# A change to a kernel

A Trainium2 kernel in Tile. Each change is traced through the code before it is run; then its result is given, and at the end why.

## The inputs

From the reference program:

~~~python
D_MODEL = 2048
BATCH = 1
SEQ = 256
DEPTH = 1
HEAD_DIM = 128
A_HEADS = D_MODEL // (2 * HEAD_DIM)
A_WIDTH = A_HEADS * HEAD_DIM
DILATED_PAIRS = ((128, 1), (512, 4), (2048, 16))
BLK = 128
ROPE_THETA = 500000.0
A_ROT_DIM = HEAD_DIM // 4
B_HEADS = D_MODEL // (2 * HEAD_DIM)
MLA_Q_RANK = D_MODEL // 4
MLA_KV_RANK = D_MODEL // 4
MLA_NOPE = 128
MLA_ROPE = 64
MLA_V = 128
B_WIDTH = B_HEADS * MLA_V
MIX_WIDTH = A_WIDTH + B_WIDTH
IN_SPLITS = [A_WIDTH, 2 * A_WIDTH, 3 * A_WIDTH, 3 * A_WIDTH + MLA_Q_RANK,
             3 * A_WIDTH + MLA_Q_RANK + MLA_KV_RANK]
IN_COLS = 3 * A_WIDTH + MLA_Q_RANK + MLA_KV_RANK + MLA_ROPE
PEER_HEADS = 8
PEER_N_KEYS = 128
PEER_N_EXPERTS = PEER_N_KEYS ** 2
PEER_TOPK = 16
PEER_KEY_DIM = 256
PEER_CHUNK = 128
DN_ALPHA = (2 * DEPTH) ** 0.25
DN_BETA = (8 * DEPTH) ** -0.25
kernel_name = 'hybrid_dilated_mla_peer_block'
_first_inputs = setup_inputs
_narrow_inputs = setup_inputs
~~~

The reference program's inputs, by name, type and shape:

~~~text
x: float32 [1, 256, 2048]
c: float32 [1, 2048]
w_ada: float32 [1, 2048, 12288]
b_ada: float32 [1, 12288]
w_in: float32 [1, 2048, 4160]
g_q_lat: float32 [1, 512]
g_kv_lat: float32 [1, 512]
w_uq: float32 [1, 512, 1536]
w_uk: float32 [1, 512, 1024]
w_uv: float32 [1, 512, 1024]
g_out_a: float32 [1, 1024]
g_out_b: float32 [1, 1024]
w_o: float32 [1, 2048, 2048]
ln1_g: float32 [1, 2048]
ln1_b: float32 [1, 2048]
w_pq: float32 [1, 2048, 2048]
sub_key_1: float32 [1, 128, 128]
sub_key_2: float32 [1, 128, 128]
u_table: float32 [1, 16384, 2048]
v_table: float32 [1, 16384, 2048]
ln2_g: float32 [1, 2048]
ln2_b: float32 [1, 2048]
~~~

## The kernel

This version passes the check below. Parts that the changes do not touch are left out, as marked.

~~~python
import itertools
from contextlib import ExitStack
import numpy as np
import concourse.bass as bass
import concourse.tile as tile
from concourse import mybir
from concourse._compat import with_exitstack
F32 = mybir.dt.float32
F32R = mybir.dt.float32r
BF16 = mybir.dt.bfloat16
U32 = mybir.dt.uint32
AF = mybir.ActivationFunctionType
ALU = mybir.AluOpType
AX = mybir.AxisListType
PSUM = bass.MemoryType.PSUM
DRAM = bass.MemoryType.DRAM
P = 128
T = 256
D = 2048
KC = D // P
NKEY = 128
HEADS = 8
TOPK = 16
ALPHA = 2.0 ** 0.25
NEG = -1.0e30
LOWEST = -3.4e38
C_IDENT, C_IOTA = 0, 128
C_COSA, C_SINA, C_COSB, C_SINB = 256, 288, 320, 384
C_NEGA, C_CNT, C_NEGB = 448, 832, 1216
C_END = 1600
V_BADA, V_GQ, V_GKV, V_GOUT = 0, 96, 100, 104
V_C = 120
V_END = 136
F32_PIECES = (4, 3, 2, 3)
PULLS = (2, 1, 1, 3, 0, 1, 1, 1, 3, 1, 0, 1)
PULL_WO = (2, 3, 0, 1, 1, 1, 1, 1, 0, 0, 1, 2)
WO_ORDER = ((0, 2), (0, 3), (1, 2), (1, 3), (1, 1), (0, 0), (1, 0), (0, 1), (2, 0), (2, 1), (2, 2), (2, 3))
IN_ORDER = (
# ... lines 39 to 43 left out
LT_SLOT = (8, 4)
RAW_RING = (0, 1, 2)
PULL_PQ = (4, 4, 0, 0, 2, 0, 0, 5, 6, 0, 2, 0)
Q_FIRST = 2
EARLY = 10.4
LATE = 6
PULL_U = (2.32, 2.23, 1.88, 1.67, 1.83, 2.15, 2.15, 2.41, 2.57, 2.53, 2.28, 2.75, 2.72, 3.19, 2.79, 3.42)
SH1, SC1, G1, SH2, SC2, G2 = 0, 16, 32, 48, 64, 80
@with_exitstack
def tile_hybrid_peer_block(ctx: ExitStack, tc: tile.TileContext, a, out):
    nc = tc.nc
    base = ctx.enter_context(tc.tile_pool(name="base", bufs=1))
    stream = ctx.enter_context(tc.tile_pool(name="stream", bufs=2))
    dram = ctx.enter_context(tc.tile_pool(name="dram", bufs=1, space=DRAM))
    psum = ctx.enter_context(tc.tile_pool(name="psum", bufs=2, space=PSUM))
    def bank(tag, name):
        return psum.tile([P, 512], F32, tag=tag, name=name, bufs=4 if tag == "mm" else 2)
    def banks8(name):
        return [bank(("mm", "mm", "mm", "mm", "tr", "tr", "sm", "sm")[i], f"{name}{i}") for i in range(8)]
    def bcast_row(dst, src_row):
        n = dst.shape[-1]
        nc.sync.dma_start(dst, bass.AP(tensor=src_row.tensor, offset=src_row.offset, ap=[[0, P], [1, n]]))
    def load_piece(src, name, pool=None):
        raw = (pool or stream).tile([P, 4, 512], F32, tag="raw", name=f"raw_{name}", bufs=1 if pool else 3)
        nc.sync.dma_start(raw, src)
        return raw
    ready = {}
    def prepare(src, name):
        ready[name] = piece(src, name)
    def piece(src, name, pool=None):
        if name in ready:
            return ready.pop(name)
        raw = load_piece(src, name, pool)
        parts = []
        for j in range(2):
            hi = stream.tile([P, 2, 512], F32R, tag="hi", name=f"hi_{name}_{j}", bufs=4)
            nc.scalar.copy(hi, raw[:, 2 * j:2 * j + 2, :])
            lo = stream.tile([P, 2, 512], F32R, tag="lo", name=f"lo_{name}_{j}", bufs=4)
            nc.vector.tensor_sub(lo, raw[:, 2 * j:2 * j + 2, :], hi.bitcast(F32))
            parts.append((hi, lo))
        return parts
    def natural_mm(pss, src, k0, name, first, last):
        for j, (hi, lo) in enumerate(piece(src, name)):
            for th in range(2):
                ts = slice(th * P, (th + 1) * P)
                for i in range(2):
                    k = k0 + 2 * j + i
                    mm3(pss[th], act_hi[:, k, ts], act_lo[:, k, ts], hi[:, i, :], lo[:, i, :],
                        start=first and j == 0 and i == 0, stop=last and j == 1 and i == 1)
    def transposed_mm(pss, src, k0, name, first, last):
        for j, (hi, lo) in enumerate(piece(src, name)):
            for e in range(4):
                es = slice(e * P, (e + 1) * P)
                for i in range(2):
                    k = k0 + 2 * j + i
                    mm3(pss[e], hi[:, i, es], lo[:, i, es], act_hi[:, k, :], act_lo[:, k, :],
                        start=first and j == 0 and i == 0, stop=last[e] and j == 1 and i == 1)
    def stacked_mm(pss, src, k0, name, first, last):
        for j, (hi, lo) in enumerate(piece(src, name)):
            hi, lo = (w.rearrange("p a (b n) -> p (a b) n", n=2 * P) for w in (hi, lo))
            for e in range(2):
                es = slice(e * P, (e + 1) * P)
                for i in range(4):
                    k = k0 + 4 * j + i
                    nc.tensor.matmul(pss[e], hi[:, i, es], act[:, k], start=first and j == 0 and i == 0, stop=False)
                    nc.tensor.matmul(pss[e][:, 1], lo[:, i, es], act_hi[:, k, :], start=False,
                                     stop=last and j == 1 and i == 3)
    def mm3(o, sh, sl, mh, ml, start, stop):
        nc.tensor.matmul(o, sh, mh, start=start, stop=False)
        nc.tensor.matmul(o, sh, ml, start=False, stop=False)
        nc.tensor.matmul(o, sl, mh, start=False, stop=stop)
    def natural_f32(pss, src, act, name):
        raw = stream.tile([P, 4, 512], F32, tag="raw", name=f"raw_{name}", bufs=3)
        nc.sync.dma_start(raw, src)
        for th in range(2):
            for i in range(4):
                nc.tensor.matmul(pss[th], act[:, i, th * P:(th + 1) * P], raw[:, i, :], start=i == 0, stop=i == 3)
    def transposed_f32(pss, src, act, name):
        raw = stream.tile([P, 4, 512], F32, tag="raw", name=f"raw_{name}", bufs=3)
        nc.sync.dma_start(raw, src)
        for e in range(4):
            for i in range(4):
                nc.tensor.matmul(pss[e][:, :T], raw[:, i, e * P:(e + 1) * P], act[:, i, :], start=i == 0, stop=i == 3)
    def split(hi, lo, src):
        nc.scalar.copy(hi, src)
        nc.vector.tensor_sub(lo, src, hi.bitcast(F32))
    uid = [0]
    last_rstd = [None]
    def rstd_of(pool, var, n, eps):
        uid[0] += 1
        ve = pool.tile([P, n], F32, tag=f"rs_ve{n}", name=f"rs_ve{uid[0]}", bufs=1)
        nc.vector.tensor_scalar(ve, var, eps, None, op0=ALU.add)
        r = pool.tile([P, n], F32, tag=f"rs_r{n}", name=f"rs_r{uid[0]}", bufs=4)
        nc.scalar.activation(r, ve, AF.Sqrt)
        nc.vector.reciprocal(r, r)
        t = pool.tile([P, n], F32, tag=f"rs_t{n}", name=f"rs_t{uid[0]}", bufs=1)
# ... lines 140 to 144 left out
    def ln_stats(pool, src, eps=1e-5):
        uid[0] += 1
        st = pool.tile([P, 4, 6], F32, tag="ln_st", name=f"ln_st{uid[0]}", bufs=2)
        for i in range(4):
            nc.vector.bn_stats(st[:, i, :], src[:, i * 512:(i + 1) * 512])
        mv = pool.tile([P, 2], F32, tag="ln_mv", name=f"ln_mv{uid[0]}", bufs=2)
        nc.vector.bn_aggr(mv, st)
        return mv, rstd_of(pool, mv[:, 1:2], 1, eps)
    def normalise(dst, src, mv, r):
        nc.vector.tensor_scalar(dst, src, mv[:, 0:1], r, op0=ALU.subtract, op1=ALU.mult)
    ident = base.tile([P, P], F32, name="ident")
    cols = base.tile([P, V_END], F32, name="cols")
    cb = base.tile([P, D], F32, name="cb")
    ones = base.tile([P, P], F32, tag="iota", name="ones")
    nc.vector.memset(ones, 1.0)
    modc = base.tile([P, 96], F32, name="modc")
    modh = base.tile([P, 96], F32, name="modh")
    act = base.tile([P, KC, 2, T], F32R, tag="act", name="act")
    act_hi, act_lo = act[:, :, 0, :], act[:, :, 1, :]
    x1_d = dram.tile([2, P, D], F32, name="x1_d")
    g_d = dram.tile([16, P, NKEY, 16], F32, name="g_d")
    row_d = dram.tile([D], F32, name="row_d")
    def ada(pool, tag, bufs, j):
        w = pool.tile([P, D], F32, tag=tag, name=f"ada{j}", bufs=bufs).rearrange("p (z n) -> p z n", z=2)
        nc.sync.dma_start(w, a["w_ada"][j].rearrange("p (z n) -> p z n", z=2))
        for z in range(2):
            nc.vector.scalar_tensor_tensor(w[:, z, :], w[:, z, :], 1.0, cb[:, z * 1024:(z + 1) * 1024], op0=ALU.mult,
                                           op1=ALU.mult, accum_out=(modc, modh)[z][:, j:j + 1])
    def ada_bias(j0, n):
        one = 1.0 if (SC1 <= j0 < G1 or SC2 <= j0 < G2) else 0.0
        m = modc[:, j0:j0 + n]
        nc.vector.tensor_add(m, m, modh[:, j0:j0 + n])
        nc.vector.scalar_tensor_tensor(m, m, one, cols[:, j0:j0 + n], op0=ALU.add, op1=ALU.add)
    def spread_row(pool, col0, dst):
        ps = bank("sm", "spread")
        nc.tensor.transpose(ps[:16, :P], modc[:, col0:col0 + 16], ident)
        rowt = pool.tile([16, P], F32, name="rowt")
        nc.scalar.copy(rowt, ps[:16, :P])
        nc.sync.dma_start(row_d.rearrange("(c p) -> c p", p=P), rowt)
        bcast_row(dst, row_d)
    def spread_cols(dst, src, name):
        for g in range(4):
            ps = bank("tr", f"{name}_ps{g}")
            for i in range(4):
                dg = stream.tile([P, 2, 512], F32, tag="lo", name=f"{name}_dg{g}_{i}", bufs=4)[:, 0, :P]
                nc.vector.tensor_scalar(dg, ident, src[:, 4 * g + i:4 * g + i + 1], None, op0=ALU.mult)
                nc.tensor.matmul(ps[:, i * P:(i + 1) * P], ones, dg, start=True, stop=True)
            nc.scalar.copy(dst[:, g * 512:(g + 1) * 512], ps)
    def scale_rows(dst, src, r):
        nc.scalar.activation(dst, src, AF.Identity, scale=r)
    with tc.tile_pool(name="front", bufs=1) as front:
        def ada_rest():
            for j in range(G1, SH2):
                ada(front, "ada", 2, j)
                yield
            ada_bias(G1, 16)
            for kg in range(4):
                for i in range(4):
                    for j0 in (SH2, SC2):
                        ada(front, "ada", 2, j0 + 4 * kg + i)
                        yield
                for j0 in (SH2, SC2):
                    ada_bias(j0 + 4 * kg, 4)
        rest = ada_rest()
        def ada_pull(n):
            for _ in range(n):
                next(rest, None)
        pss = {}
        def w_o_piece(step):
            n, kg = WO_ORDER[step]
            order = [k for m, k in WO_ORDER if m == n]
            if kg == order[0]:
                pss[n] = [bank("mm", f"wo_ps{n}_{th}") for th in range(2)]
            natural_mm(pss[n], a["w_o"][n, kg], 4 * kg, f"wo{n}_{kg}", kg == order[0], kg == order[3])
            if 4 <= step < 11:
                n, kg = WO_ORDER[step + 1]
                prepare(a["w_o"][n, kg], f"wo{n}_{kg}")
        with tc.tile_pool(name="mix", bufs=1) as mix, ExitStack() as attn_pool:
            proj = mix.tile([P, 2, 4096], F32, name="proj")
            xnT = mix.tile([P, KC, T], F32, tag="b16", name="xnT")
            xn = []
            nc.sync.dma_start(cols, a["cols"])
            nc.sync.dma_start(ident, a["consts"][:, C_IDENT:C_IDENT + P])
            for th in range(2):
                xt = mix.tile([P, D], F32, tag=f"xt{th}", name=f"xn{th}")
                nc.sync.dma_start(xt, a["x"][th])
                xn.append(xt)
            nc.scalar.activation(cols[:, V_C:V_C + KC], cols[:, V_C:V_C + KC], AF.Silu)
            spread_cols(cb, cols[:, V_C:V_C + KC], "c")
            for th in range(2):
                mv, r = ln_stats(mix, xn[th])
                normalise(xn[th], xn[th], mv, r)
                for g in range(4):
                    ps = bank("tr", f"xnT_ps{th}_{g}")
                    for i in range(4):
                        dc = 4 * g + i
                        nc.tensor.transpose(ps[:, i * P:(i + 1) * P], xn[th][:, dc * P:(dc + 1) * P], ident)
                    nc.scalar.copy(xnT[:, 4 * g:4 * g + 4, th * P:(th + 1) * P], ps.rearrange("p (c t) -> p c t", c=4))
            def modulate(kg, h, kw, half):
                hs = slice(2 * half, 2 * half + 2)
                ks = slice(4 * kg + 2 * half, 4 * kg + 2 * half + 2)
                for j0 in (SH1, SC1):
                    ada_bias(j0 + 4 * kg + 2 * half, 2)
                for i in range(2 * half, 2 * half + 2):
                    dc = 4 * kg + i
                    nc.scalar.activation(h[:, i, :], xnT[:, dc, :], AF.Identity, bias=modc[:, SH1 + dc:SH1 + dc + 1],
                                         scale=modc[:, SC1 + dc:SC1 + dc + 1])
                split(act_hi[:, ks, :], act_lo[:, ks, :], h[:, hs, :])
                for i in range(2 * half, 2 * half + 2):
                    for th in range(2):
                        nc.tensor.matmul(kr_ps[th][:, :64], h[:, i, th * P:(th + 1) * P], kw[:, i, :],
                                         start=(kg == 0 and i == 0), stop=(kg == 3 and i == 3))
            kr_ps = [bank("sm", f"kr_ps{th}") for th in range(2)]
            def w_in_pieces(kg, ns, act):
                pss = [[bank("mm" if z < 2 else "tr", f"win_ps{kg}_{n}_{th}") for th in range(2)]
                       for z, n in enumerate(ns)]
                srcs = []
                for n in ns:
                    if (kg, n) in first:
                        srcs.append(first[kg, n])
                        continue
                    pool = RAW_RING[(8 * kg + n) % len(RAW_RING)] if kg < 3 else 0
                    pool = (None, early_a, early_b)[pool]
                    load = load_piece if n < F32_PIECES[kg] else piece
                    srcs.append(load(a["w_in"][kg, n], f"win{kg}_{n}", pool))
                for half in range(2):
                    for n, ps, src in zip(ns, pss, srcs):
                        for th in range(2):
                            ts = slice(th * P, (th + 1) * P)
                            for i in range(2 * half, 2 * half + 2):
                                if n < F32_PIECES[kg]:
                                    nc.tensor.matmul(ps[th], act[:, i, ts], src[:, i, :], start=i == 0, stop=i == 3)
                                else:
                                    hi, lo = src[half]
                                    k = 4 * kg + i
                                    mm3(ps[th], act_hi[:, k, ts], act_lo[:, k, ts], hi[:, i % 2, :], lo[:, i % 2, :],
                                        start=i == 0, stop=i == 3)
                for n, ps in zip(ns, pss):
                    for th in range(2):
                        dst = proj[:, th, n * 512:(n + 1) * 512]
                        if kg == 0:
                            nc.scalar.copy(dst, ps[th])
                        else:
                            nc.vector.tensor_add(dst, dst, ps[th])
            first = {}
            def ada_in(kg, m):
                j = (SH1, SC1)[m % 2] + 4 * kg + m // 2
                where = (m // 2 % 2) if kg else (0, 2, 1, 0)[m // 2]
                if where == 0:
                    return ada(front, "ada", 2, j)
                if where == 1:
                    return ada(mix, f"xt{m % 2}", 1, j)
                return ada((early_a, early_b)[m % 2], "raw", 1, j)
            def group_start(kg):
                h = mix.tile([P, 4, T], F32, tag="hmod", name=f"hmod{kg}")
                kw = mix.tile([P, 4, 64], F32, tag="kw", name=f"kw{kg}")
                nc.sync.dma_start(kw, a["w_kr"][kg])
                for half in range(2):
                    modulate(kg, h, kw, half)
                return h
            early_pools = ExitStack()
            early_a = early_pools.enter_context(tc.tile_pool(name="early_a", bufs=1))
            early_b = early_pools.enter_context(tc.tile_pool(name="early_b", bufs=1))
            for m in range(4):
                ada_in(0, m)
            for n in range(2):
                first[0, n] = load_piece(a["w_in"][0, n], f"win0_{n}")
            for m in range(4, 8):
                ada_in(0, m)
            for kg in range(3):
                h = group_start(kg)
                m = 0
                for ns in IN_ORDER[kg]:
                    w_in_pieces(kg, ns, h)
                    while m < ns[-1] + 1:
                        ada_in(kg + 1, m)
                        m += 1
            early_pools.close()
            hmod3 = group_start(3)
            attn = attn_pool.enter_context(tc.tile_pool(name="attn", bufs=1))
            cst = mix.tile([P, C_END - C_COSA], F32, name="cst")
            def cc(off, n):
                return cst[:, off - C_COSA:off - C_COSA + n]
            def t384(tag, name):
                return attn.tile([P, 384], F32, tag=tag, name=name, bufs=2)
            def rope(view, nh, half, c_cos, c_sin, name):
                x1 = view[:, :, :, 0:half]
                x2 = view[:, :, :, half:2 * half]
                cos = cc(c_cos, 2 * half).rearrange("p (t f) -> p t f", t=2).unsqueeze(2)
                sin = cc(c_sin, 2 * half).rearrange("p (t f) -> p t f", t=2).unsqueeze(2)
                cos = cos.broadcast_to([P, 2, nh, half])
                sin = sin.broadcast_to([P, 2, nh, half])
                tmp = []
                for j, tag in enumerate(("sm", "e", "pt")):
                    t = t384(tag, f"rope_{name}{j}")
                    tmp.append(t[:, :2 * nh * half].rearrange("p (t h f) -> p t h f", t=2, h=nh))
# ... lines 341 to 346 left out
            def attend(qk_mm, scale, neg, cnt, v, o_cols, name):
# ... lines 348 to 350 left out
                mx = mix.tile([P, 4], F32, tag="mx", name=f"mx_{name}", bufs=2)
# ... lines 352 to 378 left out
            def head_t(src_cols, name, tag):
                ps = bank("tr", f"hT_{name}")
                for i in range(2):
                    for th in range(2):
                        c0 = src_cols + i * P
                        nc.tensor.transpose(ps[:, (2 * i + th) * P:(2 * i + th + 1) * P], proj[:, th, c0:c0 + P], ident)
                t = attn.tile([P, 2, T], F32, tag=tag, name=f"hT_{name}", bufs=2)
                nc.scalar.copy(t, ps.rearrange("p (h t) -> p h t", h=2))
                return t
            def row_norm(c0, n, name):
                ms = mix.tile([P, 2], F32, tag="ms", name=f"ms_{name}", bufs=2)
                for th in range(2):
                    nc.scalar.activation(junk[:, :n], proj[:, th, c0:c0 + n], AF.Square, accum_out=ms[:, th:th + 1])
                nc.vector.tensor_scalar(ms, ms, 1.0 / n, None, op0=ALU.mult)
                r = rstd_of(mix, ms, 2, 1e-6)
                done = last_rstd[0]
                for th in range(2):
                    if n == 1024 and th == 0:
                        nc.vector.tensor_scalar(proj[:, th, c0:c0 + n], proj[:, th, c0:c0 + n], r[:, th:th + 1], None,
                                                op0=ALU.mult)
                    else:
                        scale_rows(proj[:, th, c0:c0 + n], proj[:, th, c0:c0 + n], r[:, th:th + 1])
                return done
            def to_cols(lt, c0, gcol, name):
                for g in range(2):
                    ps = bank("tr", f"{name}_ps{g}")
                    for i in range(2):
                        for th in range(2):
                            c = c0 + (2 * g + i) * P
                            nc.tensor.transpose(ps[:, (2 * i + th) * P:(2 * i + th + 1) * P], proj[:, th, c:c + P],
                                                ident)
                    for i in range(2):
                        c = 2 * g + i
                        nc.scalar.activation(lt[:, c, :], ps[:, 2 * i * P:(2 * i + 2) * P], AF.Identity,
                                             scale=cols[:, gcol + c:gcol + c + 1])
            def to_operand(c0, slot, gcol, name):
                to_cols(lt_kv, c0, gcol, name)
                split(act_hi[:, slot:slot + 4, :], act_lo[:, slot:slot + 4, :], lt_kv)
            def natural(src, act, dst, name):
                pss = [bank("mm", f"{name}_ps{th}") for th in range(2)]
                if name in LAT_F32:
                    natural_f32(pss, src, act, name)
                else:
                    natural_mm(pss, src, LT_SLOT[act is lt_kv], name, True, True)
                for th in range(2):
                    nc.scalar.copy(dst[:, th, :], pss[th])
            def transposed(src, act, dst, name):
                pss = [bank("mm", f"{name}_ps{e}") for e in range(4)]
                if name in LAT_F32:
                    transposed_f32(pss, src, act, name)
                else:
                    transposed_mm([ps[:, :T] for ps in pss], src, LT_SLOT[act is lt_kv], name, True, [True] * 4)
                for e in range(4):
                    nc.scalar.copy(dst[:, e, :], pss[e][:, :T])
            xa = mix.tile([P, D], F32, tag="xt0", name="vb")
            vb = xa.rearrange("p (t n) -> p t n", t=2)
            xb = mix.tile([P, D], F32, tag="xt1", name="qr_lt")
# ... lines 436 to 438 left out
            qk4 = mix.tile([P, KC, T], F32, tag="b16", name="qk4")
            qn, kn, qrT, lt_q = (qk4[:, 4 * j:4 * j + 4, :] for j in range(4))
            def latents():
                w_in_pieces(3, (6, 7), hmod3)
                ada_pull(PULLS[0])
                krd = mix.tile([P, 2, 2, 64], F32, tag="kw", name="krd")
                for th in range(2):
                    nc.scalar.copy(krd[:, th, 0, :], kr_ps[th][:, :64])
                nc.sync.dma_start(cst, a["consts"][:, C_COSA:])
                for n in (0, 2, 4):
                    w_in_pieces(3, (n,), hmod3)
                    ada_pull(PULLS[1])
                rope(krd[:, :, 0:1, :], 1, 32, C_COSB, C_SINB, "kr")
                nc.vector.tensor_copy(krd[:, :, 1, :], krd[:, :, 0, :])
                ps = bank("tr", "krT_ps")
                for th in range(2):
                    nc.tensor.transpose(ps[:, th * P:(th + 1) * P], krd[:, th].rearrange("p j e -> p (j e)"), ident)
                krT = attn.tile([P, T], F32, name="krT")
                nc.scalar.copy(krT, ps[:, :T])
                for c0, gcol, lt, name in ((3072, V_GQ, lt_q, "q"), (3584, V_GKV, lt_kv, "kv")):
                    row_norm(c0, 512, name)
                    to_cols(lt, c0, gcol, f"lt_{name}")
                    slot = LT_SLOT[lt is lt_kv]
                    split(act_hi[:, slot:slot + 4, :], act_lo[:, slot:slot + 4, :], lt)
                return krT
            def heads_a_in(hp):
                return head_t(hp * 256, f"q{hp}", "qT"), head_t(1024 + hp * 256, f"k{hp}", "kT")
            def heads_a(hp, qkT=None):
                qT, kT = qkT or heads_a_in(hp)
                for i in range(2):
                    h = 2 * hp + i
                    def qk(ps):
                        nc.tensor.matmul(ps[:, 0:128], qT[:, i, 0:128], kT[:, i, 0:128], start=True, stop=True)
                        nc.tensor.matmul(ps[:, 128:384], qT[:, i, 128:256], kT[:, i, :], start=True, stop=True)
                    attend(qk, 128.0 ** -0.5, cc(C_NEGA, 384), cc(C_CNT, 384),
                           lambda kb: proj[:, kb, 2048 + h * P:2048 + (h + 1) * P],
                           slice(h * P, (h + 1) * P), f"a{h}")
            def heads_b(h):
                i = h % 4
                def qk(ps):
                    rs = slice(64 * (h % 2), 64 * (h % 2) + 64)
                    nc.tensor.matmul(ps[:, 0:128], qn[:, i, 0:128], kn[:, i, 0:128], start=True, stop=False)
                    nc.tensor.matmul(ps[:, 0:128], qrT[rs, h // 2, 0:128], krT[rs, 0:128], start=False, stop=True)
                    nc.tensor.matmul(ps[:, 128:384], qn[:, i, 128:256], kn[:, i, :], start=True, stop=False)
                    nc.tensor.matmul(ps[:, 128:384], qrT[rs, h // 2, 128:256], krT[rs, :], start=False, stop=True)
                attend(qk, 192.0 ** -0.5, cc(C_NEGB, 384), None, lambda kb: vb[:, kb, h * P:(h + 1) * P],
                       slice(1024 + h * P, 1024 + (h + 1) * P), f"b{h}")
            def rope_a(n):
                rope(proj[:, :, n * 512:(n + 1) * 512].rearrange("p t (h e) -> p t h e", h=4), 4, 16,
                     C_COSA, C_SINA, f"a{n}")
# ... lines 489 to 540 left out
        with tc.tile_pool(name="res", bufs=1) as res:
            r1 = res.tile([P, 2, D], F32, name="r1")
            for th in range(2):
                nc.sync.dma_start(r1[:, th, :], a["x"][th])
            g1b = res.tile([P, D], F32, name="g1b")
            spread_cols(g1b, modc[:, G1:G1 + KC], "g1")
            lng = res.tile([P, D], F32, name="lng")
            lnb = res.tile([P, D], F32, name="lnb")
            st1 = res.tile([P, 2, 4, 6], F32, name="st1")
            st2 = res.tile([P, 2, 4, 6], F32, name="st2")
            def residual(n, th, ps):
                cs = slice(n * 512, (n + 1) * 512)
                tmp = res.tile([P, 512], F32, tag="wo_t", name=f"wo_t{n}_{th}", bufs=2)
                nc.vector.tensor_mul(tmp, ps, g1b[:, cs])
                nc.vector.scalar_tensor_tensor(r1[:, th, cs], r1[:, th, cs], ALPHA, tmp, op0=ALU.mult, op1=ALU.add)
                nc.vector.bn_stats(st1[:, th, n, :], r1[:, th, cs])
# ... lines 557 to 567 left out
            kept = [res.tile([P, 4, 2, 512], F32R, tag=f"kept{j}", name=f"kept{j}") for j in range(2)]
            parts = []
            for kg in range(4):
                raw = stream.tile([P, 4, 512], F32, tag="raw", name=f"raw_wo3_{kg}", bufs=3)
                nc.sync.dma_start(raw, a["w_o"][3, kg])
                for j in range(2):
                    if kg < 2:
                        hi, lo = kept[kg][:, 2 * j], kept[kg][:, 2 * j + 1]
                    else:
                        hi = stream.tile([P, 2, 512], F32R, tag="hi", name=f"hi_wo3_{kg}_{j}", bufs=4)
                        lo = stream.tile([P, 2, 512], F32R, tag="lo", name=f"lo_wo3_{kg}_{j}", bufs=4)
                    split(hi, lo, raw[:, 2 * j:2 * j + 2, :])
                    parts.append((hi, lo))
            def last_columns(th):
                ps = bank("mm", f"wo_ps3_{th}")
                ts = slice(th * P, (th + 1) * P)
                for k in range(KC):
                    hi, lo = parts[k // 2]
                    mm3(ps, act_hi[:, k, ts], act_lo[:, k, ts], hi[:, k % 2, :], lo[:, k % 2, :], start=k == 0,
                        stop=k == KC - 1)
                residual(3, th, ps)
            chain = []
            def norm_of(st, name):
                mv = res.tile([P, 2], F32, tag="mv", name=f"mv_{name}", bufs=4)
                nc.vector.bn_aggr(mv, st)
                r = rstd_of(res, mv[:, 1:2], 1, 1e-5)
                nm = res.tile([P, 1], F32, tag="nm", name=f"nm_{name}", bufs=4)
                chain.append(nc.vector.tensor_scalar(nm, mv[:, 0:1], r, -1.0, op0=ALU.mult, op1=ALU.mult))
                return mv, r, nm
            def affine(th):
                last_columns(th)
                mv, r, _ = norm_of(st1[:, th], f"r1_{th}")
                for n in range(4):
                    xc = r1[:, th, n * 512:(n + 1) * 512]
                    cs = slice(n * 512, (n + 1) * 512)
                    nc.vector.scalar_tensor_tensor(xc, xc, mv[:, 0:1], lng[:, cs], op0=ALU.subtract, op1=ALU.mult)
                    nc.vector.scalar_tensor_tensor(xc, xc, r, lnb[:, cs], op0=ALU.mult, op1=ALU.add)
                    nc.vector.bn_stats(st2[:, th, n, :], xc)
                nc.sync.dma_start(x1_d[th], r1[:, th])
                return norm_of(st2[:, th], f"x1_{th}")
            xT = res.tile([P, KC, T], F32, tag="kept0", name="xT")
            def to_xT(th, r, nm):
                ts = slice(th * P, (th + 1) * P)
                for n in range(4):
                    xc2 = res.tile([P, 512], F32, tag="xc2", name=f"xc2_{th}_{n}", bufs=3)
                    nc.scalar.activation(xc2, r1[:, th, n * 512:(n + 1) * 512], AF.Identity, bias=nm, scale=r)
                    ps = bank("tr", f"h2_ps{th}_{n}")
                    for i in range(4):
                        nc.tensor.transpose(ps[:, i * P:(i + 1) * P], xc2[:, i * P:(i + 1) * P], ident)
                    nc.scalar.copy(xT[:, 4 * n:4 * n + 4, ts], ps.rearrange("p (c t) -> p c t", c=4))
            def to_h2(kg):
                h = res.tile([P, 4, T], F32, tag="h2", name=f"h2_{kg}", bufs=1)
                for i in range(4):
                    dc = 4 * kg + i
                    nc.scalar.activation(h[:, i, :], xT[:, dc, :], AF.Identity, bias=modc[:, SH2 + dc:SH2 + dc + 1],
                                         scale=modc[:, SC2 + dc:SC2 + dc + 1])
                split(act_hi[:, 4 * kg:4 * kg + 4, :], act_lo[:, 4 * kg:4 * kg + 4, :], h)
# ... lines 625 to 630 left out
            with tc.issue_after(chain[3].ins):
                to_xT(1, r, nm)
                zero = res.tile([P, 512], BF16, name="zero")
                nc.vector.memset(zero, 0.0)
                q_ps = banks8("wpq_ps")
                def w_pq_piece(n, kg):
                    transposed_mm([q_ps[2 * n + e // 2][:, e % 2 * T:(e % 2 + 1) * T] for e in range(4)],
                                  a["w_pq"][n, kg], 4 * kg, f"wpq{n}_{kg}", False,
                                  [kg == 3 and e % 2 == 1 for e in range(4)])
# ... lines 640 to 654 left out
    with tc.tile_pool(name="back", bufs=1) as back:
        def w_tile(c, name):
            return back.tile([P, 4, T], F32, tag=f"W{c % 16}", name=name)
        W = [None] * 32
# ... lines 659 to 675 left out
        with tc.tile_pool(name="sel", bufs=1) as sel:
            iota = base.tile([P, P], F32, tag="iota", name="iota")
            nc.sync.dma_start(iota, a["consts"][:, C_IOTA:C_IOTA + P])
            sk = []
            for s in range(2):
                skt = sel.tile([P, P], F32, name=f"sk{s}")
                nc.sync.dma_start(skt, a["sub_keys"][s])
                sk.append(skt)
            i1n = sel.tile([P, T], F32, name="i1n")
            i1T = sel.tile([P, T], F32, name="i1T")
            i2T = sel.tile([P, T], F32, name="i2T")
            gT = sel.tile([P, T], F32, name="gT")
            def top16(src, vals, idxs, n, name):
                tmp = sel.tile([P, 256], F32, tag="mr", name=f"mr_{name}", bufs=1)
                nc.vector.max(vals[:, 0:8], src)
                nc.vector.match_replace(tmp[:, :n], vals[:, 0:8], src, LOWEST)
                nc.vector.max(vals[:, 8:16], tmp[:, :n])
                nc.vector.max_index(idxs[:, 0:8], vals[:, 0:8], src)
                nc.vector.max_index(idxs[:, 8:16], vals[:, 8:16], tmp[:, :n])
            tv = [sel.tile([P, 2, HEADS, TOPK], F32, name=f"tv{th}") for th in range(2)]
            ti = [sel.tile([P, 2, HEADS, TOPK], U32, name=f"ti{th}") for th in range(2)]
            qT = []
            def axis_top(g):
                for th in range(2):
                    ts = slice(th * P, (th + 1) * P)
                    ps = bank("mm", f"sc_ps{th}_{g}")
                    for i in range(4):
                        nc.tensor.matmul(ps[:, i * P:(i + 1) * P], qT[g][:, i, ts], sk[i % 2], start=True, stop=True)
                    s4 = sel.tile([P, 512], F32, tag="s4", name=f"s4_{th}_{g}", bufs=2)
                    nc.scalar.copy(s4, ps)
                    for i in range(4):
                        h, s = 2 * g + i // 2, i % 2
                        top16(s4[:, i * P:(i + 1) * P], tv[th][:, s, h, :], ti[th][:, s, h, :], P, f"{th}_{g}_{i}")
                        yield 1.0
            def pair_top(th):
                ts = slice(th * P, (th + 1) * P)
                v = tv[th]
                fi = sel.tile([P, 2, HEADS, TOPK], F32, tag="fi", name=f"fi{th}")
                nc.vector.tensor_copy(fi, ti[th])
                cv = sel.tile([P, HEADS, TOPK], F32, tag="cv", name=f"cv{th}")
                ci = sel.tile([P, HEADS, TOPK], U32, tag="ci", name=f"ci{th}")
                cand = sel.tile([P, HEADS, 80], F32, tag="cand", name=f"cand{th}")
# ... lines 718 to 727 left out
                res = sel.tile([P, 3, HEADS, TOPK], F32, tag="res", name=f"res{th}")
                pf, over, row, col = [sel.tile([P, HEADS, TOPK], F32, tag=f"pos{j}", name=f"pos{th}_{j}")
                                      for j in range(4)]
                low, shifted, part = [sel.tile([P, HEADS, TOPK], U32, tag=f"au{j}", name=f"au{th}_{j}")
# ... lines 732 to 745 left out
                for s in range(2):
                    af = (row, col)[s]
                    for hh in range(2):
                        hs = slice(4 * hh, 4 * hh + 4)
                        eq = sel.tile([P, NKEY, 16], F32, tag="stg", name=f"eq{th}_{s}_{hh}", bufs=2)
# ... lines 751 to 762 left out
                gs = sel.tile([P, HEADS], F32, tag="gs", name=f"gs{th}")
# ... lines 764 to 774 left out
            def scatter(th, on_vector):
                for tb in range(8 * th, 8 * th + 8):
                    stg = sel.tile([P, NKEY, 16], F32, tag="stg", name=f"stg{tb}", bufs=2)
                    for b in range(4):
                        ps = bank(("sm", "tr")[b % 2], f"g_ps{tb}_{b}")
                        o1 = sel.tile([P, 4, P], F32, tag="o1", name=f"o1_{tb}_{b}", bufs=2)
# ... lines 781 to 789 left out
                        for q in range(4):
                            t = tb * 16 + b * 4 + q
                            o2 = sel.tile([P, P], F32, tag="o2", name=f"o2_{t}", bufs=4)
# ... lines 793 to 797 left out
                    nc.sync.dma_start(g_d[tb], stg)
            def mixed(first, second, ratio):
                spent = [0.0, 0.0]
                gens = [first, second]
                while gens[0] is not None or gens[1] is not None:
                    j = 1 if gens[0] is None or (gens[1] is not None and spent[1] < ratio * spent[0]) else 0
                    c = next(gens[j], None)
                    if c is None:
                        gens[j] = None
                    else:
                        spent[j] += c
                        yield c
            def puller(work):
                left = [0.0]
                def pull(budget):
                    left[0] += budget
                    while left[0] > 0:
                        c = next(work, None)
                        if c is None:
                            return
                        left[0] -= c
                return pull
# ... lines 820 to 837 left out
        with tc.tile_pool(name="val", bufs=1) as val:
            y = val.tile([P, 2, D], F32, name="y")
            gates = [None]
            def v_weights(c):
                if c % 2 == 0:
                    gates[0] = val.tile([P, 16, 8, 16], F32, tag="gl", name=f"gl{c}", bufs=1)
                    nc.sync.dma_start(gates[0], g_d[:, :, 4 * c:4 * c + 8, :].rearrange("b p i t -> p b i t"))
                i0 = c % 2 * 4
                wv = W[c].rearrange("p i (b t) -> p b i t", b=16)
                nc.vector.tensor_mul(wv, wv, gates[0][:, :, i0:i0 + 4, :])
                whi = val.tile([P, 4, T], F32R, tag="whi", name=f"whi{c}", bufs=2)
                wlo = val.tile([P, 4, T], F32R, tag="wlo", name=f"wlo{c}", bufs=2)
                split(whi, wlo, W[c])
                return whi, wlo
            def v_half(half, late):
                pss = banks8(f"v_ps{half}")
                for cl in range(16):
# ... lines 855 to 872 left out
            for c in range(16, 32):
# ... lines 874 to 881 left out
                if c in (26, 28):
                    th = (c - 26) // 2
                    x1 = stream.tile([P, D], F32, tag="raw", name=f"x1_{th}", bufs=3)
# ... lines 885 to 888 left out
            rows = base.tile([P, 2, D], F32, tag="act", name="ln2_rows")
# ... lines 890 to 892 left out
            for i in range(LATE):
                raw = stream.tile([P, 4, 512], F32, tag="raw", name=f"raw_late{i}", bufs=3)
                nc.sync.dma_start(raw, a["v"][P - LATE + i])
                sub = []
                for j in range(2):
                    if i < 4:
                        hi = back.tile([P, 2, 512], F32R, tag=f"W{4 * i + 2 * j}", name=f"hi_late{i}_{j}")
                        lo = back.tile([P, 2, 512], F32R, tag=f"W{4 * i + 2 * j + 1}", name=f"lo_late{i}_{j}")
                    else:
                        hi = stream.tile([P, 2, 512], F32R, tag="hi", name=f"hi_late{i}_{j}", bufs=4)
                        lo = stream.tile([P, 2, 512], F32R, tag="lo", name=f"lo_late{i}_{j}", bufs=4)
# ... lines 904 to 906 left out
            root = val.tile([P, 1], F32, name="root")
            nc.scalar.activation(root, gates[0][:, 0, 0, 0:1], AF.Sqrt)
            for th in range(2):
                ts = slice(th * P, (th + 1) * P)
                yt = y[:, th]
                st = val.tile([P, 4, 6], F32, tag="ln_st", name=f"fin_st{th}", bufs=2)
                for n in range(4):
# ... lines 914 to 921 left out
                    tmp = val.tile([P, 512], F32, tag="fin_t", name=f"fin_t{th}_{n}", bufs=2)
# ... lines 923 to 925 left out
                mv = val.tile([P, 2], F32, tag="ln_mv", name=f"fin_mv{th}", bufs=2)
                nc.vector.bn_aggr(mv, st)
                z = stream.tile([P, 4, 512], F32, tag="raw", name=f"fin_z{th}", bufs=3)
# ... lines 929 to 943 left out
    for half, oc, os in ((16, C_COSA, C_SINA), (32, C_COSB, C_SINB)):
# ... lines 945 to 956 left out
def _layout(i):
    def tiles(w, n):
        k, m = w.shape
        return np.ascontiguousarray(w.reshape(k // 512, 4, P, m // n, n).transpose(0, 3, 2, 1, 4))
    w_in = i["w_in"][0]
    w_uq = i["w_uq"][0].reshape(512, HEADS, 192)
    w_uq = np.concatenate([w_uq[:, :, :128].reshape(512, 1024), w_uq[:, :, 128:].reshape(512, 512)], 1)
    u = i["u_table"][0].reshape(P, 64, 2, 2, 8, P)
    cols = np.concatenate([i["b_ada"][0].reshape(96, P), i["g_q_lat"][0].reshape(4, P), i["g_kv_lat"][0].reshape(4, P),
                           i["g_out_a"][0].reshape(8, P), i["g_out_b"][0].reshape(8, P), i["c"].reshape(KC, P)], 0)
    cont = np.ascontiguousarray
    return {
        "consts": _consts(),
        "cols": cont(cols.T),
        "x": cont(i["x"].reshape(2, P, D)),
        "w_ada": cont(i["w_ada"][0].reshape(D, 96, P).transpose(1, 2, 0)),
        "w_in": tiles(w_in[:, :4096], 512),
        "w_kr": cont(w_in[:, 4096:].reshape(4, 4, P, 64).transpose(0, 2, 1, 3)),
        "w_uq": tiles(w_uq, 512)[0],
        "w_uk": tiles(i["w_uk"][0], 512)[0],
        "w_uv": tiles(i["w_uv"][0], 512)[0],
        "w_o": cont(tiles(i["w_o"][0], 512).transpose(1, 0, 2, 3, 4)),
        "w_pq": cont(tiles(i["w_pq"][0], 512).transpose(1, 0, 2, 3, 4)),
        "ln1_g": cont(i["ln1_g"].reshape(1, D)),
        "ln1_b": cont(i["ln1_b"].reshape(1, D)),
        "ln2_g": cont(i["ln2_g"].reshape(1, D)),
        "ln2_b": cont(i["ln2_b"].reshape(1, D)),
        "sub_keys": cont(np.stack([i["sub_key_1"][0].T, i["sub_key_2"][0].T])),
        "u": cont(u.transpose(1, 3, 5, 4, 2, 0)).reshape(64, 2, P, 4, 512),
        "v": cont(i["v_table"][0].reshape(P, P, D).transpose(1, 0, 2)).reshape(P, P, 4, 512),
    }
def kernel(**inputs):
    import concourse.bacc as _bacc
    from concourse.bass_utils import run_bass_kernel_spmd as _run
    arrays = _layout({k: np.asarray(v) for k, v in inputs.items()})
    nc = _bacc.Bacc("TRN2", target_bir_lowering=False, num_devices=1)
    aps = {k: nc.dram_tensor(f"in_{k}_dram", v.shape, mybir.dt.from_np(v.dtype), kind="ExternalInput").ap()
           for k, v in arrays.items()}
    out = nc.dram_tensor("out_0_dram", (1, T, D), F32, kind="ExternalOutput").ap()
    with tile.TileContext(nc) as tc:
        tile_hybrid_peer_block(tc, aps, out)
    r = _run(nc, [{f"in_{k}_dram": v for k, v in arrays.items()}], core_ids=[0])
    return r.results[0]["out_0_dram"]
~~~

## The check

Each version is built for the chip and then run in the instruction-level simulator with its race detector on. The run must end, and the outputs must be finite and agree with the reference within bounds. A version can fail by a data race, a semaphore race, a deadlock, NaN or inf, wrong values, a read of memory that it has not written, or a refusal by the build. The simulator fills memory that was never written with NaN and refuses most reads of bytes that still belong to an earlier tile. Tile gives a tile its slot at its first write; tiles of one tag take their slots in the order in which the code first writes them, while other ready work may be reordered; a deadlock over slots is found when the kernel is built. The race detector takes semaphore waits and drains, with what follows from them, as order. Queue order serves between TensorE's matmuls and transposes, except in the row-tile case below; on another engine it does not order a compute instruction's write after an earlier compute instruction's read, whatever the distance. It also counts as data races, when nothing orders them, two engines on one PSUM bank and 32-partition quadrant, reads included; two matmuls from different row tiles of one tiling mode into one bank and quadrant; and two Pool instructions in which different Q7 cores both read or both write the same 16 partitions, the cores being counted from each operand's start partition. A wait on an engine's compute instruction covers its earlier compute instructions. Most reads of SBUF or PSUM bytes last written under another tensor's name are refused, padding included.

## Change 1, to the kernel above

~~~diff
--- before.py
+++ after.py
@@ -31,7 +31,7 @@
 V_BADA, V_GQ, V_GKV, V_GOUT = 0, 96, 100, 104
 V_C = 120
 V_END = 136
-F32_PIECES = (4, 3, 2, 3)
+F32_PIECES = (3, 2, 2, 2)
 PULLS = (2, 1, 1, 3, 0, 1, 1, 1, 3, 1, 0, 1)
 PULL_WO = (2, 3, 0, 1, 1, 1, 1, 1, 0, 0, 1, 2)
 WO_ORDER = ((0, 2), (0, 3), (1, 2), (1, 3), (1, 1), (0, 0), (1, 0), (0, 1), (2, 0), (2, 1), (2, 2), (2, 3))
@@ -230,7 +230,51 @@
                 nc.sync.dma_start(xt, a["x"][th])
                 xn.append(xt)
             nc.scalar.activation(cols[:, V_C:V_C + KC], cols[:, V_C:V_C + KC], AF.Silu)
-            spread_cols(cb, cols[:, V_C:V_C + KC], "c")
+            ada_ps = bank("sm", "ada_ps")
+            nc.vector.memset(ada_ps, 0.0)
+            strips = mix.tile([P, 2], F32, name="strips")
+            nc.vector.memset(strips, 0.0)
+            for g in range(4):
+                nc.vector.memset(strips[32 * g:32 * g + 1, :], 1.0)
+            early_pools = ExitStack()
+            early_a = early_pools.enter_context(tc.tile_pool(name="early_a", bufs=1))
+            early_b = early_pools.enter_context(tc.tile_pool(name="early_b", bufs=1))
+            def first_load(half):
+                ws = []
+                for k0 in range(0, KC, 8 if half == 0 else 4):
+                    for which in range(2):
+                        if half == 0:
+                            p, tag, bufs = ((front, "ada", 2), (early_a, "raw", 1), (early_b, "raw", 1))[
+                                0 if k0 == 0 else 1 + which]
+                        else:
+                            p, tag, bufs = stream, ("hi", "lo")[which], 4
+                        n = 8 if half == 0 else 4
+                        w = p.tile([P, n, T], F32, tag=tag, name=f"ada0_{half}_{k0}_{which}", bufs=bufs)
+                        nc.sync.dma_start(w, a["w_ada0"][half, which, k0 // 8, :, k0 % 8:k0 % 8 + n])
+                        ws.append((which, k0, w))
+                return ws
+            def first_ada(half, ws):
+                for which, k0, w in ws:
+                    for i in range(w.shape[1]):
+                        k, g = k0 + i, 32 * (i % 4)
+                        nc.tensor.matmul(ada_ps[g:g + 1, which * T:(which + 1) * T], cols[:, V_C + k:V_C + k + 1], w[:, i, :],
+                                         start=k < 4, stop=k >= KC - 4)
+                rows = mix.tile([P, 512], F32, tag="hmod", name=f"ada_rows{half}")
+                nc.scalar.copy(rows, ada_ps)
+                for i in range(4):
+                    nc.tensor.matmul(ada_ps[:, 2 * i:2 * i + 2], rows[:, i * P:(i + 1) * P], strips, start=True, stop=True)
+                for which, (j0, one) in enumerate(((SH1, 0.0), (SC1, 1.0))):
+                    j = j0 + 2 * half
+                    nc.vector.scalar_tensor_tensor(modc[:, j:j + 2], ada_ps[:, 4 * which:4 * which + 4:2], one,
+                                                   cols[:, j:j + 2], op0=ALU.add, op1=ALU.add)
+            ws0 = first_load(0)
+            first = {}
+            for n in range(3):
+                first[0, n] = stream.tile([P, 4, 512], F32, tag="raw", name=f"raw_win0_{n}", bufs=3)
+                nc.sync.dma_start(first[0, n][:, 0:2], a["w_in"][0, n, :, 0:2])
+            ws1 = first_load(1)
+            for n in range(3):
+                nc.sync.dma_start(first[0, n][:, 2:4], a["w_in"][0, n, :, 2:4])
             for th in range(2):
                 mv, r = ln_stats(mix, xn[th])
                 normalise(xn[th], xn[th], mv, r)
@@ -240,21 +284,26 @@
                         dc = 4 * g + i
                         nc.tensor.transpose(ps[:, i * P:(i + 1) * P], xn[th][:, dc * P:(dc + 1) * P], ident)
                     nc.scalar.copy(xnT[:, 4 * g:4 * g + 4, th * P:(th + 1) * P], ps.rearrange("p (c t) -> p c t", c=4))
+            first_ada(0, ws0)
             def modulate(kg, h, kw, half):
                 hs = slice(2 * half, 2 * half + 2)
                 ks = slice(4 * kg + 2 * half, 4 * kg + 2 * half + 2)
+                if kg == 0 and half == 1:
+                    first_ada(1, ws1)
                 for j0 in (SH1, SC1):
-                    ada_bias(j0 + 4 * kg + 2 * half, 2)
+                    if kg > 0:
+                        ada_bias(j0 + 4 * kg + 2 * half, 2)
                 for i in range(2 * half, 2 * half + 2):
                     dc = 4 * kg + i
                     nc.scalar.activation(h[:, i, :], xnT[:, dc, :], AF.Identity, bias=modc[:, SH1 + dc:SH1 + dc + 1],
                                          scale=modc[:, SC1 + dc:SC1 + dc + 1])
                 split(act_hi[:, ks, :], act_lo[:, ks, :], h[:, hs, :])
-                for i in range(2 * half, 2 * half + 2):
-                    for th in range(2):
-                        nc.tensor.matmul(kr_ps[th][:, :64], h[:, i, th * P:(th + 1) * P], kw[:, i, :],
-                                         start=(kg == 0 and i == 0), stop=(kg == 3 and i == 3))
-            kr_ps = [bank("sm", f"kr_ps{th}") for th in range(2)]
+            def rotary_keys(kg, h, kw):
+                for i in range(4):
+                    g = 64 * (i % 2)
+                    nc.tensor.matmul(kr_ps[g:g + 64, :T], kw[:, i, :], h[:, i, :], start=(kg == 0 and i < 2),
+                                     stop=(kg == 3 and i >= 2))
+            kr_ps = bank("sm", "kr_ps")
             def w_in_pieces(kg, ns, act):
                 pss = [[bank("mm" if z < 2 else "tr", f"win_ps{kg}_{n}_{th}") for th in range(2)]
                        for z, n in enumerate(ns)]
@@ -286,41 +335,33 @@
                             nc.scalar.copy(dst, ps[th])
                         else:
                             nc.vector.tensor_add(dst, dst, ps[th])
-            first = {}
             def ada_in(kg, m):
                 j = (SH1, SC1)[m % 2] + 4 * kg + m // 2
-                where = (m // 2 % 2) if kg else (0, 2, 1, 0)[m // 2]
-                if where == 0:
+                if m // 2 % 2 == 0:
                     return ada(front, "ada", 2, j)
-                if where == 1:
-                    return ada(mix, f"xt{m % 2}", 1, j)
-                return ada((early_a, early_b)[m % 2], "raw", 1, j)
+                return ada(mix, f"xt{m % 2}", 1, j)
             def group_start(kg):
                 h = mix.tile([P, 4, T], F32, tag="hmod", name=f"hmod{kg}")
                 kw = mix.tile([P, 4, 64], F32, tag="kw", name=f"kw{kg}")
                 nc.sync.dma_start(kw, a["w_kr"][kg])
                 for half in range(2):
                     modulate(kg, h, kw, half)
-                return h
-            early_pools = ExitStack()
-            early_a = early_pools.enter_context(tc.tile_pool(name="early_a", bufs=1))
-            early_b = early_pools.enter_context(tc.tile_pool(name="early_b", bufs=1))
-            for m in range(4):
-                ada_in(0, m)
-            for n in range(2):
-                first[0, n] = load_piece(a["w_in"][0, n], f"win0_{n}")
-            for m in range(4, 8):
-                ada_in(0, m)
+                    if kg == 0 and half == 0:
+                        spread_cols(cb, cols[:, V_C:V_C + KC], "c")
+                return h, kw
             for kg in range(3):
-                h = group_start(kg)
+                h, kw = group_start(kg)
                 m = 0
                 for ns in IN_ORDER[kg]:
                     w_in_pieces(kg, ns, h)
+                    if ns[0] == 0:
+                        rotary_keys(kg, h, kw)
                     while m < ns[-1] + 1:
                         ada_in(kg + 1, m)
                         m += 1
             early_pools.close()
-            hmod3 = group_start(3)
+            hmod3, kw = group_start(3)
+            rotary_keys(3, hmod3, kw)
             attn = attn_pool.enter_context(tc.tile_pool(name="attn", bufs=1))
             cst = mix.tile([P, C_END - C_COSA], F32, name="cst")
             def cc(off, n):
@@ -442,8 +483,14 @@
                 w_in_pieces(3, (6, 7), hmod3)
                 ada_pull(PULLS[0])
                 krd = mix.tile([P, 2, 2, 64], F32, tag="kw", name="krd")
+                krT = attn.tile([P, T], F32, name="krT")
+                nc.scalar.copy(krT, kr_ps[:, :T])
+                both = attn.tile([P, 64], F32, name="both")
+                nc.vector.tensor_add(both, ident[:, 0:64], ident[:, 64:128])
                 for th in range(2):
-                    nc.scalar.copy(krd[:, th, 0, :], kr_ps[th][:, :64])
+                    nc.tensor.matmul(kr_ps[:, 256 + th * 64:320 + th * 64], krT[:, th * P:(th + 1) * P], both, start=True,
+                                     stop=True)
+                    nc.scalar.copy(krd[:, th, 0, :], kr_ps[:, 256 + th * 64:320 + th * 64])
                 nc.sync.dma_start(cst, a["consts"][:, C_COSA:])
                 for n in (0, 2, 4):
                     w_in_pieces(3, (n,), hmod3)
@@ -453,7 +500,6 @@
                 ps = bank("tr", "krT_ps")
                 for th in range(2):
                     nc.tensor.transpose(ps[:, th * P:(th + 1) * P], krd[:, th].rearrange("p j e -> p (j e)"), ident)
-                krT = attn.tile([P, T], F32, name="krT")
                 nc.scalar.copy(krT, ps[:, :T])
                 for c0, gcol, lt, name in ((3072, V_GQ, lt_q, "q"), (3584, V_GKV, lt_kv, "kv")):
                     row_norm(c0, 512, name)
@@ -970,6 +1016,8 @@
         "cols": cont(cols.T),
         "x": cont(i["x"].reshape(2, P, D)),
         "w_ada": cont(i["w_ada"][0].reshape(D, 96, P).transpose(1, 2, 0)),
+        "w_ada0": cont(i["w_ada"][0][:, :4096].reshape(2, 8, P, 2, 2048)[..., :512].reshape(2, 8, P, 2, 2, 256)
+                       .transpose(4, 3, 0, 2, 1, 5)),
         "w_in": tiles(w_in[:, :4096], 512),
         "w_kr": cont(w_in[:, 4096:].reshape(4, 4, P, 64).transpose(0, 2, 1, 3)),
         "w_uq": tiles(w_uq, 512)[0],
~~~

### Trace

1. The hunks, in order.
- `F32_PIECES` becomes (3, 2, 2, 2): which `w_in` pieces run as plain fp32.
- `spread_cols(cb, ...)` leaves the prologue. New there: PSUM tile `ada_ps` (tag "sm"), `strips` [128, 2], the early pools moved up, `first_load` (tags "ada", "raw", "hi", "lo"), `first_ada` (`rows`, pool `mix`, tag "hmod"), and half loads of three `first[0, n]` raws.
- `first_ada(0, ws0)` after the transposes. `modulate` calls `first_ada(1, ws1)` for kg 0, half 1, and skips `ada_bias` for kg 0.
- `rotary_keys` replaces the per-half key matmuls. `kr_ps` becomes one "sm" bank, with outputs at partitions 0 and 64.
- `ada_in` loses its early case. `group_start` spreads `cb` after half 0 and returns `h, kw`.
- `latents` folds `kr_ps` through `krT` and `both`; the later `krT` allocation goes.
- `_layout` gains `w_ada0`.

2. Layout. `w_ada[:, :4096]` becomes (2, 8, 128, 2, 2048), is cut to 512, and becomes (2, 8, 128, 2, 2, 256): k block, k, partition, which, half, column. The transpose (4, 3, 0, 2, 1, 5) gives half, which, block, partition, k, column. `[half, which, k0 // 8, :, k0 % 8:k0 % 8 + n]` is then [128, n, 256], matching `w`. Half 0 covers columns 0 to 255, which are modulation chunks 0 and 1; `j = j0 + 2 * half` agrees. The addressing is right.

3. Slots of the loads. Half 0 has k0 = 0 and 8: two "ada" tiles (two slots) and one "raw" in each early pool. Each is 8 x 256 x 4 = 8 KiB, the size those tags already had. Half 1 has k0 = 0, 4, 8, 12: four "hi" and four "lo" tiles of 4 KiB, with four slots each. Everything fits its slots at load time.

4. Is `spread_cols` stuck on "lo"? Its `dg` tiles use tag "lo", whose four slots are held by `ws1` until the matmuls of `first_ada(1, ws1)`, traced after it. Those matmuls read `cols` and `w` and write `ada_ps`; they need neither `cb` nor `dg`. As other ready work may be reordered, they can run while `dg` waits. No cycle is proved by this tag alone.

5. Legality of the new matmuls. The stationary operand is `cols[:, V_C + k:V_C + k + 1]`, 128 x 1; the output is one partition at 0, 32, 64 or 96 by 256 fp32. The Trainium skill's TensorE page puts column tiles at exactly those starts. All use the full 128 rows, so no two row tiles meet in a bank. `strips` is zeroed, then set to one at the four starts, and `ada_ps` is zeroed before use, so the unused partitions of `rows` are finite and multiplied by zero. The strided `ada_ps` read is the one PSUM input of its VectorE instruction. All legal.

6. Does accumulation in `ada_ps` hold? Take half 0, quadrant 0. which 0, k = 0 has `start` and writes columns 0:256; k = 4 adds. Then which 1, k = 0 also has `start`, in the same bank and quadrant. The Trainium skill's PSUM page says a starting matmul clears the written-bits of the whole 2 KiB bank over the quadrants written. Columns 0:256 now have clear bits. Next comes which 0, k = 8, without `start`: it overwrites. The sums of k = 0 to 7 are lost for the shift. In half 1 the same happens at k = 4, losing k = 0 to 3. The initial memset does not help, because it supplies zero and not the lost partial sum. If the kernel ran, SH1 chunks 0 to 3 would be finite but wrong.

7. Tag "hmod" in pool `mix`, opened with `bufs=1`: one slot, as neither allocation passes its own `bufs`. First writes in code order:
- `ada_rows0`, in `first_ada(0, ws0)`; its last readers are the four `strips` matmuls, so it is released.
- `hmod0`, first written by the activations of `modulate(0, h, kw, 0)` into `h[:, 0:2]`.
- `ada_rows1`, first written by `nc.scalar.copy(rows, ada_ps)` inside `modulate(0, h, kw, 1)`.
- `hmod1`, for the next group.

8. Can `ada_rows1` get the slot? It must wait for `hmod0` to be released, and that waits for every access to `hmod0`. Accesses remaining at that point: the half 1 activations `h[:, i, :]` for i = 2, 3, the `split` reading `h[:, 2:4]`, the `w_in_pieces(0, ...)` matmuls and `rotary_keys(0, h, kw)`. The activations read `modc[:, 2:4]` as bias and `modc[:, 18:20]` as scale. With `ada_bias` skipped for kg 0, the only writer of these is `scalar_tensor_tensor` in `first_ada(1)`, reading `ada_ps`, written by matmuls whose stationary operand is `rows[:, i * P:(i + 1) * P]`, that is `ada_rows1`.

9. The circle: copy into `ada_rows1` -> release of `hmod0` -> `hmod0[:, 2:4]` activations -> `modc` chunks 2, 3 -> `strips` matmuls -> `ada_rows1`. Could reordering break it? Every edge is a data dependence or the slot itself, and `hmod0` takes its slot earlier in code order, so no order of ready work frees it. Giving `ada_rows1` the slot first would contradict the order of first writes in the tag. The cycle stands on every schedule and is visible while the kernel is built.

10. Remaining places. `kr_ps`: i even writes partitions 0 to 63, i odd 64 to 127; starts at kg 0, i = 0 and 1 touch separate quadrants, so neither clears the other. In `latents`, `krT` copies both halves, and `both` (two stacked 64-wide identities) sums them into columns 256:384, which the earlier group never used. `krT` is rewritten only after its matmul readers, and Tile tracks that. "sm" has two slots: `ada_ps` and `kr_ps`. With `F32_PIECES[0]` = 3, `first[0, 0..2]` are used as raw fp32, as loaded; both halves of each are written by DMA before use. These close.

11. Weighing. Two faults stand: the written-bits loss of step 6, which would show only as wrong outputs after a run, and the slot cycle of steps 7 to 9, which stops the build. The second is met first and does not depend on schedule. The forecast is a deadlock over the single "hmod" slot.

Verdict before the run: it deadlocks (chance of passing: 2 in 100).

### Result

The version deadlocked.

~~~text
DeadlockException: Deadlock detected!
Tile ada_rows1_359 (needed by I-360, InstTensorCopy from kernel.py::263) is waiting for a slot of tag 'hmod' of pool 'mix' (bufs=1); all of that tag's slots are held by hmod0_264.
Tile raw_win0_3_425 (needed by I-426, InstDMACopy from kernel.py::68) is waiting for a slot of tag 'raw' of pool 'stream' (bufs=3); all of that tag's slots are held by raw_win0_0_114, raw_win0_1_116, raw_win0_2_118.
Tile raw_win0_7_593 (needed by I-594, InstDMACopy from kernel.py::68) is waiting for a slot of tag 'raw' of pool 'early_a' (bufs=1); all of that tag's slots are held by raw_win0_4_467.
Tile kw1_634 (needed by I-635, InstDMACopy from kernel.py::346) is waiting for a slot of tag 'kw' of pool 'mix' (bufs=1); all of that tag's slots are held by kw0_265.
Tile raw_win1_0_658 (needed by I-659, InstDMACopy from kernel.py::68) is waiting for a slot of tag 'raw' of pool 'early_b' (bufs=1); all of that tag's slots are held by raw_win0_5_509.
Tile iota_4063 (needed by I-4064, InstDMACopy from kernel.py::724) is waiting for a slot of tag 'iota' (without tag= or offset=, a tile's tag is its name) of pool 'base' (bufs=1); all of that tag's slots are held by ones_69.
Tile ln2_rows_16628 (needed by I-16629, InstDMACopy from kernel.py::65) is waiting for a slot of tag 'act' of pool 'base' (bufs=1); all of that tag's slots are held by act_73.
Tile ada75_3578 (needed by I-3579, InstDMACopy from kernel.py::169) is waiting for a slot of tag 'ada' of pool 'front' (bufs=2); all of that tag's slots are held by ada59_3574, ada74_3570.
If the tiles on a line above must be live at the same time, raise bufs= for their tag or give some of them another tag.
  line 1044, in kernel: with tile.TileContext(nc) as tc:
~~~

## Trying a fix

Steps 7 to 9 found the build fault: `ada_rows1_359`, I-360, waits for the one `hmod` slot of pool `mix`, held by `hmod0_264`. A repair must move `rows` off that tag; the `xt0` and `xt1` slots are idle after the transposes. Step 6's separate loss in `ada_ps` is mended too.

~~~diff
--- before.py
+++ after.py
@@ -255,10 +255,13 @@
                 return ws
             def first_ada(half, ws):
+                room = mix.tile([P, 2, 512], F32, tag=f"xt{half}", name=f"ada_rows{half}")
+                rows, zeros = room[:, 0, :], room[:, 1, :]
+                nc.vector.memset(zeros, 0.0)
+                nc.tensor.matmul(ada_ps, zeros[:, :P], zeros, start=True, stop=False)
                 for which, k0, w in ws:
                     for i in range(w.shape[1]):
                         k, g = k0 + i, 32 * (i % 4)
                         nc.tensor.matmul(ada_ps[g:g + 1, which * T:(which + 1) * T], cols[:, V_C + k:V_C + k + 1], w[:, i, :],
-                                         start=k < 4, stop=k >= KC - 4)
-                rows = mix.tile([P, 512], F32, tag="hmod", name=f"ada_rows{half}")
+                                         start=False, stop=k >= KC - 4)
                 nc.scalar.copy(rows, ada_ps)
                 for i in range(4):
~~~

Each `room` takes 4 KiB of an existing 8 KiB slot whose `xn` tile is already transposed, so nothing in `hmod0` is awaited. The zero matmul overlaps every sum and precedes it; without later starts, both column halves accumulate in any order. The next users of `xt0` and `xt1` are the weights of group 1. Risks are a later slot cycle or a space total the deadlock hid, and left-out `IN_ORDER` lines on which `rotary_keys` depends. Chance of passing: 77 in 100.

The patched version stopped with an error in the simulator.

~~~text
RuntimeError: I-250: start=False matmul into ada_ps_92 outside an open accumulation group in that PSUM bank (none started, already stopped, or the data belongs to another group): missing start=True?
~~~

### A second try, on top of the first

The build now gets past the slot cycle; the first try's patch fell short in its stop flags. Counting from `hmod0_264` and allowing for the three numbers added before them, the 32 weight matmuls of `first_ada(0, ws0)` are I-226 to I-257. I-250 is the 25th: `which` 1, k = 8, at partition 0. Just before it, `which` 0 with k = 12 to 15 carried `stop=k >= KC - 4`, and k = 12 closed the group of partition 0's quadrant, which both column halves now share. Half 1 would meet the same at k = 12 of `which` 1. This repair keeps the group open until both halves are summed. A closing zero matmul over the whole bank does that and, overlapping every sum, is not tied to which half finishes first.

~~~diff
--- before.py
+++ after.py
@@ -263,5 +263,6 @@
                         k, g = k0 + i, 32 * (i % 4)
                         nc.tensor.matmul(ada_ps[g:g + 1, which * T:(which + 1) * T], cols[:, V_C + k:V_C + k + 1], w[:, i, :],
-                                         start=False, stop=k >= KC - 4)
+                                         start=False, stop=False)
+                nc.tensor.matmul(ada_ps, zeros[:, :P], zeros, start=False, stop=True)
                 nc.scalar.copy(rows, ada_ps)
                 for i in range(4):
~~~

The first zero matmul opens all four quadrants, the 32 sums add inside them, and the last one adds zero everywhere and closes them before `rows` is copied. The `strips` matmuls then start groups of their own, and half 1 repeats the pattern. In `rotary_keys` each quadrant of `kr_ps` starts and stops once. What remains is a fault in code not yet run, such as the key fold, the left-out `IN_ORDER`, or a race. Chance of passing: 80 in 100.

The patched version passed the check.

The run confirms that the "hmod" cycle is gone and that both sums of `ada_ps` hold for the check; no chip ran the patched version. The patch cures the slot fault and keeps the whole change. `rows` now waits for the readers of `xn`, and each half has one extra memset and two extra bank-wide matmuls. The first zero matmul ran without the closing one only with the old stop flags; clearing the stop flags without a closing matmul was not tried. Moving `rows` off the tag was not the only possible repair, as the first try had it: the message also offers a second slot for "hmod", which was not tried.

## Why change 1 failed

Two rules matter here, and the first alone decides the deadlock. A tile of a tag at `bufs=1` keeps the slot until its last access, and the message shows `hmod0` holding it. Before the change, "hmod" held only the group tiles, and the sums of `modc` needed no tile of that tag.

The second rule concerns the sums that share a bank and quadrant. By the Trainium skill's PSUM page, a start clears the written-bits of the whole bank over the quadrants written, so the second of two interleaved sums must not start while the first still has terms to add; the patch uses one start for both column halves. The simulator also tracks open groups: after a stop in the quadrant it refused a matmul without a start. On the chip, the page says, the stop flag has no effect on the bits, so that refusal was the check's alone. Before the change these sums were formed on the Vector engine by `accum_out` and used no bank.

On a chip. The build stops while the instructions are being ordered, so no program exists and nothing reaches a chip.

On a chip. The build stops while the instructions are being ordered, so no program exists and nothing reaches a chip.

The trace in hindsight. The forecast was right, and steps 7 to 9 decided it. Step 10 leaned lightly on `IN_ORDER`, which is left out. Step 11 is wrong that the loss of step 6 would show only as wrong outputs after a run. The changed code carries the same stop flags as the first try, whose matmul at k = 8 of `which` 1 the simulator refused after the stop at k = 12 of `which` 0, before there were any outputs to compare.

Step 4's open doubt on tag "lo" is settled: the deadlock message lists no "lo" tile, and the patched version still sends `dg` behind `ws1`.

Step 6's fault, `which` 1 clearing the bits under the partial sums of `which` 0, was not run in its original form. It follows from the PSUM page. The patched version does not have it: in each half one zero matmul starts the bank, the weight matmuls all add, and a second zero matmul stops it.

To carry over. When a helper that borrows a single-slot tag is called from inside the code filling another tile of that tag, check whether the rest of that filling depends on the helper's result. If so, the slot wait closes a circle that no ordering can break. Where two sums are interleaved in one bank and quadrant, one start before both keeps the partial sums, and one stop after both satisfies the simulator's group check.
